# A change to a kernel

A Trainium2 kernel in Tile. Each change is traced through the code before it is run; then its result is given, and at the end why.

## The inputs

From the reference program:

~~~python
D_MODEL = 2048
BATCH = 1
SEQ = 512
DEPTH = 1
N_META = 16
CONV_W = D_MODEL // 2
N_CONV_GROUPS = 16
CONV_K = 3
RWKV_W = D_MODEL // 2
HEAD_N = 64
N_RWKV_HEADS = RWKV_W // HEAD_N
DECAY_LORA = 96
AAA_LORA = 96
GATE_LORA = 256
D_FF = 5632
FFN_K = 3
RMS_EPS = 1e-6
GN_EPS = 64e-5
DECAY_SCALE = math.exp(-0.5)
CONV_COLS = 3 * CONV_W
RWKV_COLS = 3 * RWKV_W + DECAY_LORA + AAA_LORA + GATE_LORA
IN_COLS = CONV_COLS + RWKV_COLS
kernel_name = "hymba_conv_rwkv7_hybrid_layer"
_drawn_inputs = setup_inputs
def setup_inputs(seed: int = 0) -> dict:
    key = jax.random.key(seed)
    ks = jax.random.split(key, 24)
    f32 = jnp.float32
    nrm = lambda k, shape, s: jax.random.normal(k, shape, f32) * s
    d = D_MODEL
    return {
        "x": nrm(ks[0], (BATCH, SEQ, d), 1.0),
        "meta_tokens": nrm(ks[1], (N_META, d), 1.0),
        "g_pre_mix": 1.0 + nrm(ks[2], (d,), 0.05),
        "w_in": nrm(ks[3], (d, IN_COLS), d ** -0.5),
        "conv_w": nrm(ks[4], (CONV_K, CONV_W), CONV_K ** -0.5),
        "mu_rwkv": jax.random.uniform(ks[5], (RWKV_COLS,), f32, 0.1, 0.9),
        "w_decay_up": nrm(ks[6], (DECAY_LORA, RWKV_W), 0.1 * DECAY_LORA ** -0.5),
        "w0": nrm(ks[7], (RWKV_W,), 0.5) - 0.5,
        "a_up": nrm(ks[8], (AAA_LORA, RWKV_W), 0.1 * AAA_LORA ** -0.5),
        "a0": nrm(ks[9], (RWKV_W,), 0.1),
        "g_up": nrm(ks[10], (GATE_LORA, RWKV_W), GATE_LORA ** -0.5),
        "k_k": 0.85 + nrm(ks[11], (RWKV_W,), 0.05),
        "k_a": 1.0 + nrm(ks[12], (RWKV_W,), 0.05),
        "r_k": nrm(ks[13], (N_RWKV_HEADS, HEAD_N), 0.1),
        "ln_x_w": 1.0 + nrm(ks[14], (RWKV_W,), 0.05),
        "ln_x_b": nrm(ks[15], (RWKV_W,), 0.02),
        "w_out": nrm(ks[16], (CONV_W + RWKV_W, d), (CONV_W + RWKV_W) ** -0.5),
        "g_post_mix": 1.0 + nrm(ks[17], (d,), 0.05),
        "g_pre_ffn": 1.0 + nrm(ks[18], (d,), 0.05),
        "w_gate_up": nrm(ks[19], (d, 2 * D_FF), d ** -0.5),
        "conv_ffn": nrm(ks[20], (FFN_K, D_FF), FFN_K ** -0.5),
        "w_down": nrm(ks[21], (D_FF, d), D_FF ** -0.5),
        "g_post_ffn": 1.0 + nrm(ks[22], (d,), 0.05),
    }
def setup_inputs(seed=0):
    import zlib
    import numpy as np
    out = dict(_drawn_inputs(seed))
    spreads = {}
    factors = {'w_decay_up': 8.0,
     'a_up': 3.415,
     'a0': 2.672,
     'k_k': 8.0,
     'ln_x_w': 3.116,
     'ln_x_b': 7.673}
    for name, (base, spread) in spreads.items():
        noise = np.random.default_rng([zlib.crc32(name.encode()), seed]).standard_normal(out[name].shape)
        drawn = base * np.exp(spread * noise) if base else spread * noise
        out[name] = __import__('jax').numpy.asarray(drawn.astype(out[name].dtype))
    for name, factor in factors.items():
        out[name] = (out[name] * factor).astype(out[name].dtype)
    return out
~~~

## The kernel

This version passes the check below. Parts that the changes do not touch are left out, as marked.

~~~python
import heapq
import math
from contextlib import ExitStack, contextmanager
import numpy as np
import concourse.bass as bass
import concourse.tile as tile
from concourse import mybir
F32 = mybir.dt.float32
F32R = mybir.dt.float32r
AF = mybir.ActivationFunctionType
ALU = mybir.AluOpType
AX = mybir.AxisListType
# ... lines 13 to 15 left out
SEQ = 512
META = 16
L = SEQ + META
KT = D // 128
CW = 1024
NP = 8
C = 32
# ... lines 23 to 26 left out
FF = 5632
NF = FF // 128
GF = 4
NG = NF // GF
EPS = 1e-6
GN_EPS = 64e-5
DS = math.exp(-0.5)
COLS = {}
NCOL = 0
for _n, _w in (("g_pre", KT), ("mu", 28), ("w0", NP), ("a0", NP), ("k_k", NP), ("k_a", NP), ("r_k", NP),
               ("lnw", NP), ("lnb", NP), ("conv_w", 3 * NP), ("g_post", KT), ("g_ffn", KT),
               ("conv_ffn", 3 * NF), ("g_post_ffn", KT)):
    COLS[_n] = NCOL
    NCOL += _w
T_WD, T_AD, T_GD, T_K, T_R, T_V, T_CC, T_CH, T_CB = 0, 1, 2, 4, 12, 20, 28, 36, 44
NT_IN = 52
KORD = (0, 1, 2, 3, 4, 5, 6, 8, 9, 10, 11, 12, 13, 14, 15, 7)
HW = 258
HA = 264
D1, D2, D3, F3 = 1.4, 1.5, 2.75, 0.85
NS, NSE, NDE, ND, SD = 3.0, 3.42, 8.0, 8.15, 13.0
PD1, PD2, PD3 = 4.69, 14.27, 1.82
LD, L1, L2, PO, FC = 4.5, 3.2, 3.0, 7.0, 0.68
I1, I2, I3, I4, I5, MD = 2.0, 3.5, 4.0, (29.0, 34.0, 34.0, 34.0), 5.0, 0.75
LAG, LATE = 7, 6
# ... lines 52 to 62 stand in the diff
TRIES = 8
LAND, GAP = 1.2, {"PE": 0.3, "DVE": 0, "ACT": 0, "POOL": 0, "SP": 0}
RANK = dict.fromkeys(("scan", "load", "inv", "ahead", "last", "prep", "lora", "norm", "lorain", "rkv", "conv"), 2)
class Tile:
    def __init__(self, pool, shape, dtype, kw):
        self.pool, self.shape, self.dtype, self.kw = pool, shape, dtype, kw
        self.key = (pool, kw.get("tag", kw.get("name")))
        self.bufs = kw.get("bufs", pool.bufs)
        self.real = None
        self.uses = []
        if pool.space == "dram":
            self.ids = np.arange(shape[0])
        else:
            g = -(-shape[0] // 32)
            self.ids = np.arange(g * int(np.prod(shape[1:]))).reshape([g] + list(shape[1:]))
        self.size = self.ids.size
    def get(self):
        if self.real is None:
            self.real = self.pool.real.tile(self.shape, self.dtype, **self.kw)
        return self.real
class View:
    def __init__(self, tile, ops, parts, ids):
        self.tile, self.ops, self.parts, self.ids = tile, ops, parts, ids
    @property
    def shape(self):
# ... lines 88 to 90 left out
    def __getitem__(self, key):
# ... lines 92 to 96 left out
        else:
            a, b, _ = k[0].indices(parts)
            parts, ids = b - a, ids[(slice(a // 32, -(-b // 32)),) + k[1:]]
        return self.then("__getitem__", (key,), {}, parts, ids)
    def rearrange(self, pattern, **kw):
        if self.tile.pool.space == "dram":
            return self.then("rearrange", (pattern,), kw, self.parts, self.ids)
        sides = []
        for side in pattern.split("->"):
            out, group = [], None
            for w in side.replace("(", " ( ").replace(")", " ) ").split():
                if w == "(":
                    group = []
                elif w == ")":
                    out.append(group)
                    group = None
                elif group is None:
                    out.append([w])
                else:
                    group.append(w)
            sides.append(out)
        size = {}
        for n, group in zip(self.ids.shape, sides[0]):
            known = 1
            for w in group:
                if w in kw:
                    size[w] = kw[w]
                    known *= kw[w]
            for w in group:
                if w not in size:
                    size[w] = n // known
        names = [w for g in sides[0] for w in g]
        ids = self.ids.reshape([size[w] for w in names])
        ids = ids.transpose([names.index(w) for g in sides[1] for w in g])
        ids = ids.reshape([int(np.prod([size[w] for w in g])) for g in sides[1]])
        return self.then("rearrange", (pattern,), kw, self.parts, ids)
    def unsqueeze(self, d):
        return self.then("unsqueeze", (d,), {}, self.parts, np.expand_dims(self.ids, d))
    def to_broadcast(self, shape):
        ids = np.broadcast_to(self.ids, (len(self.ids),) + tuple(shape[1:]))
        return self.then("to_broadcast", (shape,), {}, self.parts, ids)
    def bitcast(self, dtype):
        return self.then("bitcast", (dtype,), {}, self.parts, self.ids)
    def get(self):
        x = self.tile.get()
        for name, args, kw in self.ops:
            x = getattr(x, name)(*args, **kw)
        return x
# ... lines 145 to 150 left out
class Pool:
    def __init__(self, plan, real, bufs, space="sbuf"):
        self.plan, self.real, self.bufs, self.space = plan, real, bufs, space
    def tile(self, shape, dtype, **kw):
        t = Tile(self, shape, dtype, kw)
        return View(t, (), shape[0], t.ids)
class Engine:
    def __init__(self, plan, name, real):
        self.plan, self.name, self.real = plan, name, real
    def __getattr__(self, op):
        def call(*args, **kw):
            if self.plan.on:
                return self.plan.keep(self, op, args, kw)
            real = [x.get() if isinstance(x, View) else x for x in args]
            return getattr(self.real, op)(*real, **{k: x.get() if isinstance(x, View) else x for k, x in kw.items()})
        return call
class Plan:
    def __init__(self, tc):
        self.tc, self.on, self.kept, self.stage, self.rank, self.pe_rank = tc, False, [], 0, 2, 2
        self.head = 0.0
    @contextmanager
    def step(self, rank, pe=None):
        old = self.rank, self.pe_rank
        self.stage += 1
        self.rank, self.pe_rank = rank, rank if pe is None else pe
        yield
        self.rank, self.pe_rank = old
    def keep(self, engine, op, args, kw):
# ... lines 179 to 184 left out
        for a, write in [(a, False) for a in ins] + [(a, True) for a in outs]:
            if isinstance(a, View):
                m = a.mask()
                for j, n, w in a.tile.uses:
                    if (w or write) and n & m and j != x["i"]:
                        x["deps"].add(j)
                a.tile.uses.append((x["i"], m, write))
        self.kept.append(x)
    def slots(self):
        rings, seen = {}, {}
        for x in self.kept:
            for a in [x["out"]] + x["ins"]:
                if isinstance(a, View) and a.tile not in seen and a.tile.pool.space != "dram":
                    seen[a.tile] = True
                    ring = rings.setdefault(a.tile.key, [])
                    if len(ring) < a.tile.bufs:
                        ring.append(a.tile)
# ... lines 202 to 210 left out
    def time(self, x):
# ... lines 212 to 230 left out
        if e == "ACT":
            t = 0.15 + 0.00087 * n if psum else 0.19 + 0.00084 * n
            return t + (0.09 if isinstance(x["kw"].get("scale"), View) or isinstance(x["kw"].get("bias"), View) else 0)
# ... lines 234 to 243 left out
        return 0.155 + 0.00104 * n + (0.06 if isinstance(x["kw"].get("scalar"), View) else 0)
# ... lines 245 to 247 left out
    def two(self, x):
        e = x["engine"].name
        if e == "POOL":
            return x["op"] == "tensor_tensor"
        big = [a for a in x["ins"] if len(a.shape) > 1 and int(np.prod(a.ids.shape)) > 64]
        return e == "DVE" and len(big) > 1 and all(a.tile.pool.space == "sbuf" for a in big)
# ... lines 254 to 261 left out
    def order(self):
        self.slots()
        units, of, last = [], {}, None
        for x in self.kept:
            pe = x["engine"].name == "PE"
            if pe and last and last[-1]["out"].tile is x["out"].tile and last[-1]["stage"] == x["stage"]:
                last.append(x)
                of[x["i"]] = of[last[0]["i"]]
                continue
            units.append([x])
# ... lines 272 to 274 left out
        self.units, self.after = units, [[] for _ in units]
        self.before = [{of[j] for x in xs for j in x["deps"]} - {u} for u, xs in enumerate(units)]
        for u, vs in enumerate(self.before):
            for v in vs:
                self.after[v].append(u)
        self.cost = [sum(self.time(x) for x in xs) for xs in units]
        self.engine = [xs[0]["engine"].name for xs in units]
        self.kind = [0 if e == "SP" else xs[0]["rank"] for e, xs in zip(self.engine, units)]
        first = self.paths()
        best = None
        for _ in range(TRIES):
            began, ends = self.run(list(zip(self.kind, first)))
# ... lines 287 to 295 left out
    def paths(self):
# ... lines 297 to 299 left out
        for u in seq:
            for v in self.after[u]:
                left[v] -= 1
                if not left[v]:
                    seq.append(v)
        fill = [u for u in range(n) if self.kind[u] == FILL]
        then = dict(zip(fill, fill[1:]))
        at = [0.0] * n
        for u in reversed(seq):
            at[u] = min([at[v] - self.lag(u, v) for v in self.after[u]], default=0.0) - self.cost[u]
# ... lines 310 to 312 left out
    def back(self, ends):
        left, ready = [len(a) for a in self.after], [0.0] * len(self.units)
# ... lines 315 to 334 left out
    def run(self, rank):
# ... lines 336 to 339 left out
        free["PE"] = self.head
# ... lines 341 to 346 left out
        for _ in units:
# ... lines 348 to 355 left out
            if e in ("DVE", "POOL") and self.two(x):
                end, two = busy["POOL" if e == "DVE" else "DVE"]
                if two and end > t:
                    aside = [u]
                    while e == "DVE" and go[e] and self.two(units[aside[-1]][0]):
                        aside.append(heapq.heappop(go[e])[1])
                    u = aside.pop() if not self.two(units[aside[-1]][0]) else aside.pop(0)
# ... lines 363 to 365 left out
                    if self.two(x):
# ... lines 367 to 372 left out
            if e == "ACT":
                k = self.TABLE.get(x["kw"].get("func"), 0)
# ... lines 375 to 381 left out
            free[e], busy[e] = start + d, (start + d, self.two(x))
            dma = x["op"] == "dma_start"
            if dma and e == "POOL":
                ring.append((self.land(x, start + d), n))
            end = ring[-1][0] if dma and e == "POOL" else self.land(x, start + d) if dma else start + d + (0.22 if e == "PE" else 0)
            for v in self.after[u]:
# ... lines 388 to 393 left out
    def give(self):
        self.on = False
        with self.tc.manual_schedule():
            for x in self.order():
                getattr(x["engine"], x["op"])(*x["args"], **x["kw"])
        for x in self.kept:
            for a in [x["out"]] + x["ins"]:
                if isinstance(a, View):
                    a.tile.uses = []
        self.kept = []
def hymba(tc, I, out, ysp=None):
    nc = tc.nc
    plan = Plan(tc)
    V, S, G, PE, SP = (Engine(plan, n, e) for n, e in (("DVE", nc.vector), ("ACT", nc.scalar), ("POOL", nc.gpsimd),
                                                       ("PE", nc.tensor), ("SP", nc.sync)))
    ctx = ExitStack()
    def pool(ctx, name, bufs, kind="sbuf"):
        kw = {} if kind == "sbuf" else {"space": PSUM if kind == "psum" else DRAM}
        return Pool(plan, ctx.enter_context(tc.tile_pool(name=name, bufs=bufs, **kw)), bufs, kind)
    cp, ap, wp = pool(ctx, "cp", 1), pool(ctx, "ap", 1), pool(ctx, "wp", 2)
    mp, dp = pool(ctx, "mp", 2, "psum"), pool(ctx, "dp", 1, "dram")
    plan.on = True
# ... lines 416 to 418 left out
    z0 = cp.tile([128, 1], F32, name="z0")
    V.memset(z0, 0.0)
    S.activation(out=z0, in_=z0, func=AF.Copy, scale=1.0)
# ... lines 422 to 427 left out
    def wload(src, into=None):
        raw = wp.tile([128, 2 * HW], F32, name="raw", bufs=3)[:, :512]
        hi, lo = into or (wp.tile([128, 512], F32R, name="whi", bufs=3), wp.tile([128, 512], F32R, name="wlo", bufs=3))
        with plan.step(0.5):
            SP.dma_start(raw, src)
            S.copy(hi, raw)
            V.tensor_tensor(out=lo, in0=raw, in1=hi.bitcast(F32), op=ALU.subtract)
        return hi, lo
    def gemm(src, mov, spans, first=None, into=None, kept=None, parts=1):
        for ku in range(KT // 4):
# ... lines 438 to 441 left out
            for k4 in range(4):
                k = ku * 4 + k4
                ws = slice(k4 * 128, k4 * 128 + 128)
# ... lines 445 to 454 left out
    def fill(g):
        g = iter(g)
        while True:
            with plan.step(2, FILL):
# ... lines 459 to 463 left out
    def split(x, hi, lo, scale=None):
        if scale is None:
            S.copy(hi, x)
            V.tensor_tensor(out=lo, in0=x, in1=hi.bitcast(F32), op=ALU.subtract)
        else:
            S.activation(out=hi, in_=x, func=AF.Copy, scale=scale)
            V.scalar_tensor_tensor(out=lo, in0=x, scalar=scale, in1=hi.bitcast(F32), op0=ALU.mult, op1=ALU.subtract)
    def a_tiles(k, n):
        hi = ap.tile([128, L], F32R, name=f"ahi{k}")
        lo = ap.tile([128, L], F32R, name=f"alo{k}")
        return hi[:, :n], lo[:, :n]
    def rsqrt_guess(m, r, q):
        S.activation(out=r, in_=m, func=AF.Abs_reciprocal_sqrt)
        S.activation(out=q, in_=r, func=AF.Square)
        V.tensor_tensor(out=q, in0=m, in1=q, op=ALU.mult)
    def rms(ss, r, m, q, psp, tag, pb=2, eps=None, o=None):
        n = r.shape[-1]
        ps = psp.tile([128, 512], F32, name="psn", tag=tag, bufs=pb)[:, :n]
        for i, x in enumerate(ss):
            PE.matmul(ps, ones.to_broadcast([128, 128]), x, start=(i == 0), stop=(i == len(ss) - 1))
        if eps is None:
            V.tensor_scalar(out=m, in0=ps, scalar1=1.0 / D, scalar2=EPS, op0=ALU.mult, op1=ALU.add)
        else:
            V.scalar_tensor_tensor(out=m, in0=ps, scalar=1.0 / D, in1=eps, op0=ALU.mult, op1=ALU.add)
        rsqrt_guess(m, r, q)
        V.tensor_scalar(out=q, in0=q, scalar1=-0.5, scalar2=1.5, op0=ALU.mult, op1=ALU.add)
        V.tensor_tensor(out=r if o is None else o, in0=r, in1=q, op=ALU.mult)
    HL = ((0, 264), (264, 528))
    HY = ((0, 258), (258, TY))
    with ExitStack() as ctx1:
        p1, aux, stp = pool(ctx1, "p1", 1), pool(ctx1, "aux", 2, "psum"), pool(ctx1, "st", 2, "psum")
        par[0] = p1.tile([128, NMIX], F32, name="parm")
        SP.dma_start(par[0][:, :KT], I["par"][:, :KT])
# ... lines 497 to 501 left out
        for i in range(3):
            t = p1.tile([128, 2, 2, 64], F32, name=f"SUV{i}")
            G.memset(t, 0.0)
            SUV.append(t)
        AT = p1.tile([128, NC, 2, 2, C], F32, name="AT")
        G.memset(AT, 0.0)
        xs = []
        ss = []
        for k in range(KT):
            xr = p1.tile([128, LP], F32, name="krv"[k % 3], bufs=2)[:, :L]
            SP.dma_start(xr, I["xT"][k])
            if k == 1:
                SP.dma_start(par[0][:, KT:], I["par"][:, KT:NMIX])
                V.tensor_scalar(out=omu[:, :28], in0=par[0][:, COLS["mu"]:COLS["mu"] + 28], scalar1=-1.0, scalar2=1.0,
                                op0=ALU.mult, op1=ALU.add)
                V.tensor_scalar(out=omu[:, 28:], in0=par[0][:, COLS["k_a"]:COLS["k_a"] + NP], scalar1=-1.0, scalar2=1.0,
                                op0=ALU.mult, op1=ALU.add)
            if k == 2:
                V.memset(ones, 1.0)
                SP.dma_start(cst, I["cst"][:, 256:])
                SP.dma_start(par[1], I["par"][:, NMIX:])
            if k == 0:
                first = wload(I["w_in"][0][0])
            hi, lo = a_tiles(k, L)
            split(xr, hi, lo, pc("g_pre", k))
            xs.append((hi, lo))
            sq = p1.tile([128, LP], F32, name=("sg", "al", "t1", "t2", "t3", "Pi")[k if k < 2 else 2 + k % 4])[:, :L]
            S.activation(out=sq, in_=xr, func=AF.Square)
            if k < 2:
                ss.append(sq)
            else:
                (G, V)[k % 2].tensor_tensor(out=ss[k % 2], in0=ss[k % 2], in1=sq, op=ALU.add)
        norm1 = []
        def inproj(t, halves, into=None):
            ps = mp.tile([128, 2, 512], F32, name="mps")
            yield from gemm(I["w_in"][t], xs, [(ps[:, i, :b - a], a, b) for i, (a, b) in enumerate(halves)],
                            first if t == 0 else None, into, None, 1 if t in (T_WD, T_AD) else PARTS)
            return ps
        def evac(ps, t0, o, halves):
            rstd = norm1[0]
            with plan.step(0.6):
                if halves[0][1] - halves[0][0] == halves[1][1] - halves[1][0]:
                    n = halves[0][1] - halves[0][0]
                    a = halves[0][0]
# ... lines 546 to 548 left out
                else:
                    for i, (a, b) in enumerate(halves):
                        V.tensor_tensor(out=o[:, a - t0:b - t0], in0=ps[:, i, :b - a], in1=rstd[:, a:b], op=ALU.mult)
        def shift(ps, mi, o):
# ... lines 553 to 555 left out
            G.memset(zm[:, 0:1], 0.0)
            S.activation(out=zm[:, 1:], in_=z, func=AF.Copy, scale=pc("mu", mi))
            V.scalar_tensor_tensor(out=o, in0=z, scalar=omu[:, mi:mi + 1], in1=zm[:, :L], op0=ALU.mult, op1=ALU.add)
# ... lines 559 to 562 left out
        SP.dma_start(blk, I["cst"][:, 128:256])
# ... lines 564 to 579 left out
        def lora_in(t):
            if t == T_WD:
                wad = p1.tile(xr_shape, F32R, name="XR", bufs=2).rearrange("r c a p h t -> r (c a p h t)")
                wd, ad = inproj(t, HL), inproj(T_AD, HL, [
                    (wad[:, 1024 * i:1024 * i + 512], wad[:, 1024 * i + 512:1024 * i + 1024]) for i in range(KT // 4)])
                for _ in range(KT):
                    next(wd)
# ... lines 587 to 593 left out
                ps0 = yield from wd
                rstd = p1.tile([128, L], F32, name="rstd")
                m, q = p1.tile([128, LP], F32, name="t1"), p1.tile([128, LP], F32, name="t2")
                for a, b in HL:
                    rms([x[:, a:b] for x in ss], rstd[:, a:b], m[:, a:b], q[:, a:b], aux, "aux")
                norm1.append(rstd)
# ... lines 600 to 615 left out
        def lora(P, n):
# ... lines 617 to 620 left out
            raw = []
            for k in range(m // 128):
                raw.append(p1.tile([128, 128], F32, name="lr", bufs=2))
                SP.dma_start(raw[k], I["lora"][P, :, 128 * (n + k):128 * (n + k) + 128])
            yield 0, L1
            for k, x in enumerate(raw):
# ... lines 627 to 629 left out
            for k in range(m // 128):
                x, ws = lox[n + k], slice(128 * k, 128 * k + 128)
# ... lines 632 to 644 left out
        def rkv(P):
            for nm, T in (("k", T_K), ("r", T_R), ("v", T_V)):
                o = p1.tile([128, LP], F32, name=nm, bufs=2)
                G.memset(o[:, L:], 0.0)
                yield from shifted(T + P, o[:, :L])
                st[nm, P] = o
        def prep(P):
# ... lines 652 to 658 left out
            G.memset(sg[:, L:], 0.0)
            SP.dma_start(sg[:, :L], lsp[P][0])
            al = p1.tile([128, LP], F32, name="al")
            G.memset(al[:, L:], 0.0)
            SP.dma_start(al[:, :L], lsp[P][1])
            cs = sg
            for a, b in ((0, 9 * C), (9 * C, LP)):
                V.tensor_tensor_scan(out=cs[:, a:b], data0=smask[:, :b - a], data1=sg[:, a:b], initial=0.0, op0=ALU.mult,
                                     op1=ALU.add)
# ... lines 668 to 785 left out
        def load(s):
            inverses(s, 0)
            yield 0, SD
        def inverse(s):
# ... lines 790 to 793 left out
            H = C // 2
            tb = p1.tile([128, 2 * C * C + C], F32, name="tb")[:NQ]
            bb, tt = tb[:, :C * C + C], tb[:, C * C:]
# ... lines 797 to 901 left out
        def head_norm(P, tags):
# ... lines 903 to 936 left out
            if not ahead:
                g = p1.tile([128, L], F32, name="lo")
                SP.dma_start(g, lsp[P][2])
                V.scalar_tensor_tensor(out=yc, in0=yc, scalar=pc("lnb", P), in1=g, op0=ALU.add, op1=ALU.mult)
                SP.dma_start(ysp[NP + P], yc[:, T0:])
            else:
                o = p1.tile([128, LP], F32, name="k", bufs=2)[:, T0:L]
                V.scalar_tensor_tensor(out=o, in0=yc[:, T0:], scalar=pc("lnb", P), in1=g[:, T0:], op0=ALU.add,
# ... lines 945 to 949 left out
        def conv(j):
# ... lines 951 to 954 left out
            G.tensor_tensor(out=zc, in0=zc, in1=zh, op=ALU.mult)
# ... lines 956 to 958 left out
            S.activation(out=u, in_=zc[:, 0:TY], func=AF.Copy, scale=pc("conv_w", j))
            for i in (1, 2):
                V.scalar_tensor_tensor(out=u, in0=zc[:, i:i + TY], scalar=pc("conv_w", i * NP + j), in1=u,
                                       op0=ALU.mult, op1=ALU.add)
            zb = p1.tile([128, TY], F32, name="z", bufs=2)
            evac(ps, T0, zb, HB)
            (G if j < NP - 1 else V).tensor_tensor(out=u, in0=u, in1=zb, op=ALU.mult)
# ... lines 966 to 971 left out
        def task(name, gen, after, rank):
            tasks.append([rank, name, gen, after, 0.0])
        loras = [("lora", i, n) for i in range(NP) for n in range(3)]
        for P in range(NP):
# ... lines 976 to 981 left out
            if p:
                task(("inv", s), inverse(s), [("prep", P)], 0)
                task(("ahead", s), ahead(s), [("prep", P)] + ([("scan", s - 1)] if s else loras), 0)
                task(("load", s), load(s), [("inv", s)] + ([("half", s - 1)] if s else []), 0)
                task(("scan", s), scan(s), [("ahead", s), ("load", s)] + ([("scan", s - 1)] + ([("norm", s - 2)] if s > 1 else []) if s else []), 0)
# ... lines 987 to 999 left out
        while tasks or any(fills) or cur:
# ... lines 1001 to 1004 left out
            if go:
# ... lines 1006 to 1011 left out
                try:
                    with plan.step(RANK[t[1][0]]):
# ... lines 1014 to 1032 left out
            try:
                with plan.step(RANK[cur[0][0]], FILL):
# ... lines 1035 to 1040 left out
        for i, k in enumerate(KORD):
# ... lines 1042 to 1046 left out
            yf.append(a_tiles(i, 2 * HA))
            ys.append([x[:, :TY] for x in yf[i]])
            split(yr, *ys[i])
        plan.give()
    with ExitStack() as ctx2:
        p2, ps2 = pool(ctx2, "p2", 1), pool(ctx2, "ps2", 1, "psum")
        WB = {"R": 5, "H": 3, "O": 3}
        h = p2.tile([128, KT, TY], F32, name="acc", bufs=1)
        hsp = dp.tile([KT + 1, 128, SEQ], F32, name="hsp")
        def two():
            return p2.tile([128, 2, 258], F32, name="q", bufs=3)
        def small(n=258):
            return two()[:, 0, :n]
        def wide(name="raw"):
            if name == "raw":
                return wp.tile([128, 2 * HW], F32, name="raw", bufs=3)
            return p2.tile([128, 2 * HW], F32, name=name, bufs=1)
        def big(tag, dtype=F32R):
            return p2.tile([128, 1024], dtype, name=tag, bufs=WB[tag])
        def rms2(ss, r, o=None):
            n = r.shape[-1]
            m = small(n)
            rms(ss, r, m, small(n), ps2, "d", o=o)
            return m
        def rms1(i):
            o = ps2.tile([128, 512], F32, name="r1p", tag="d", bufs=2)[:, :HY[i][1] - HY[i][0]]
            with plan.step(0):
                rms2([ss[i], sq[i]], r1[i], o)
            r1[i] = o
        def by_half(t):
            return [t[:, i * HW:i * HW + b - a] for i, (a, b) in enumerate(HY)]
        ss, r1 = by_half(wide("hxh")), by_half(wide("hxl"))
        hs = [a_tiles(m, 2 * HA) for m in range(KT)]
        WIN = ((0, 258), (256, TY))
        sq = [None, None]
        def mixed(x, m, i):
            a, b = HY[i]
            sq[i] = ss[i] if m == 0 else small(b - a)
            with plan.step(0 if m >= KT - 2 else 2):
                S.activation(out=sq[i], in_=x, func=AF.Square)
            if 0 < m < KT - 1:
                G.tensor_tensor(out=ss[i], in0=ss[i], in1=sq[i], op=ALU.add)
            S.activation(out=h[:, m, a:b], in_=x, func=AF.Copy, scale=pc("g_post", m))
        def residual(i):
            a, b = HY[i]
            c, d = WIN[i]
            for m in range(0, KT, 2):
                x, src = h[:, m:m + 2, a:b], I["xT"][m:m + 2, :, T0 + a:T0 + b]
                V.tensor_tensor(out=x, in0=x, in1=r1[i].unsqueeze(1).to_broadcast([128, 2, b - a]), op=ALU.mult)
                for n in range(2):
                    G.dma_start(x[:, n], src[n], accum_op=ALU.add)
                for n in (m, m + 1):
                    with plan.step(1):
                        split(h[:, n, c:d], *act(n, i), pc("g_ffn", n))
                if i:
                    SP.dma_start(hsp[m:m + 2].rearrange("m p t -> p m t"), h[:, m:m + 2, 2:])
# ... lines 1103 to 1110 left out
        H = KT // 2
        def block(n):
            return p2.tile([128, H, 2, 258], F32R, name=f"tt{n}", bufs=1)
        def plus(o, x, y):
            V.tensor_tensor(out=o, in0=x, in1=y, op=ALU.add)
        def less(o, x, y):
            V.tensor_tensor(out=o, in0=x, in1=y, op=ALU.subtract)
        def load(src):
            raw = big("R", F32)
            SP.dma_start(raw, src)
            return raw
        def parted(raw, hi=None, lo=None):
            hi, lo = hi or [big("H")], lo or [big("O")]
            n = 1024 // len(hi)
            for i, x in enumerate(hi):
                S.copy(x, raw[:, i * n:i * n + n])
            n = 1024 // len(lo)
            for i, x in enumerate(lo):
                hn = len(hi) * n // 1024
                hp = hi[0][:, i * n:i * n + n] if len(hi) == 1 else hi[i]
                V.tensor_tensor(out=x, in0=raw[:, i * n:i * n + n], in1=hp.bitcast(F32), op=ALU.subtract)
            def at(parts, c):
                n = 1024 // len(parts)
                return parts[c // n][:, c % n:c % n + 128]
            return lambda c: at(hi, c), lambda c: at(lo, c)
        T2, T3, T4 = (block(n) for n in range(3))
        def sums(j):
            y = [big(n, F32)[:, :TY] for n in ("RR" if j else "HO")]
            for x, k in zip(y, (j, H + j)):
                SP.dma_start(x, ysp[KORD[k]])
            t = two()
# ... lines 1142 to 1148 left out
        plan.head = HEAD
        for m in range(MS):
            plan.on = m >= MP
            for _ in range(JS[m]):
                sums(next(left))
            t = mp.tile([128, 2, 512], F32, name="mps")
            ps = [t[:, i] for i in range(2)]
            run(fill(gemm(I["w_out"][m], ys, [half(ps, i)[0] for i in range(2)])))
            for i in range(2):
                mixed(ps[i][:, :HY[i][1] - HY[i][0]], m, i)
            if m == 1:
                for x, o in zip(yf[:H], y12):
# ... lines 1161 to 1165 left out
        for j in range(H):
            y = again(j, wide()[:, :TY])
# ... lines 1168 to 1174 left out
        def product(raw, x, o=None, start=True):
            o = ps2.tile([128, 512], F32, name="u", bufs=2)[:, :258] if o is None else o
            w = parted(raw)
            for p, q in ((0, 0), (0, 1), (1, 0)):
                with plan.step(2, FILL):
# ... lines 1180 to 1183 left out
        def pair(n):
            a22, a21, a11, a12 = (load(I["w_pair"][n, i]) for i in (3, 2, 0, 1))
            s1 = big("R", F32)
            plus(s1, a21, a22)
            k = two()
# ... lines 1189 to 1196 left out
            c = product(a11, Y11, mp.tile([128, 2, 512], F32, name="mps")[:, 0, :258])
# ... lines 1198 to 1216 left out
        for n, m in enumerate(range(KT - 2, KT)):
            kw = p2.tile([128, KT // 4, 2, 512], F32R, name=f"tt{n}", bufs=1)
            keep = [(kw[:, ku, 0], kw[:, ku, 1]) for ku in range(KT // 4)]
            if n == 0:
                ps = [ps2.tile([128, 512], F32, name="u", bufs=2) for _ in range(2)]
            else:
                t = mp.tile([128, 2, 512], F32, name="mps")
                ps = [t[:, i] for i in range(2)]
            run(fill(gemm(I["w_out"][m - KT + 2 + MS], ys, half(ps, 0), into=keep)))
            mixed(half(ps, 0)[0][0], m, 0)
            last.append((ps, keep))
        for j in range(H):
            for x, o in zip(yf[j], y12[j]):
# ... lines 1230 to 1232 left out
        for m, (ps, keep) in zip(range(KT - 2, KT), last):
# ... lines 1234 to 1242 left out
        rb = wide("rb")
        rw = [rb[:, i * HW:i * HW + 258] for i in range(2)]
# ... lines 1245 to 1254 left out
        def chain(f, zg, up, i0=0, i1=2, s=None):
            s = {} if s is None else s
            z3 = zg.rearrange("p (i t) -> p i t", i=2)[:, i0:i1]
            r3 = rb.rearrange("p (i t) -> p i t", i=2)[:, i0:i1]
            w = slice(256 * i0, 256 * i1)
            def half3(x):
                return x[:, w].rearrange("p (i t) -> p i t", t=256)
            def c0():
                G.tensor_tensor(out=z3[:, :, :258], in0=z3[:, :, :258], in1=r3[:, :, :258], op=ALU.mult)
            def c1():
                if "u" not in s:
                    s["u"] = wide()
                S.activation(out=half3(s["u"]), in_=z3[:, :, 0:256], func=AF.Copy, scale=pc("conv_ffn", f))
            def c2():
                u3 = half3(s["u"])
                for i in (1, 2):
                    V.scalar_tensor_tensor(out=u3, in0=z3[:, :, i:i + 256], scalar=pc("conv_ffn", i * NF + f),
                                           in1=u3, op0=ALU.mult, op1=ALU.add)
# ... lines 1273 to 1281 left out
            def c4():
                if f not in hid:
                    if f % GF < 3:
                        hid[f] = [wp.tile([128, 512], F32R, name=n, bufs=3) for n in ("whi", "wlo")]
                    else:
                        hid[f] = [p2.tile([128, 2 * HW], F32R, name=n, bufs=1)[:, :SEQ] for n in ("hxh", "hxl")]
                split(s["u"][:, w], *[x[:, w] for x in hid[f]])
            return [c0, c1, c2, c3, c4]
        def plain(f, ps, pu):
            zg = wide()
            for i in range(2):
                S.copy(zg[:, i * HW:i * HW + 258], ps[i])
            return chain(f, zg, pu)
        def first(f, n):
            t = mp.tile([128, 2, 512], F32, name="mps")
            u = ps2.tile([128, 512], F32, name="u", bufs=2)
# ... lines 1298 to 1304 left out
        for b in range(4):
            def pair(n):
                return [wp.tile([128, 512], F32R, name=n, bufs=3) for _ in range(2)]
            w0.append(parted(load(I["w_gu"][0, b]), None if b < 3 else pair("whi"), None if b < 3 else pair("wlo")))
        for b in range(4):
            if b % 2 == 0:
                t = p2.tile([128, 2, 2, 1024], F32R, name=f"tt{b // 2}", bufs=1)
            w1.append(parted(load(I["w_gu"][1, b]), [t[:, b % 2, 0]], [t[:, b % 2, 1]]))
        def beside():
            yield from residual(1)
            sb = [wide() for _ in range(2)]
            for j in range(H):
                for n in (2 * j, 2 * j + 1):
                    x = sb[j % 2] if n < 4 and n % 2 == 0 else two().rearrange("p a b -> p (a b)")
                    S.activation(out=x[:, :TY], in_=h[:, n], func=AF.Square)
                    if x is not sb[j % 2]:
                        V.tensor_tensor(out=sb[j % 2][:, :TY], in0=sb[j % 2][:, :TY], in1=x[:, :TY], op=ALU.add)
                yield
            norms.append(sb)
        def normed(o, m, c):
            for i in range(o.shape[1]):
                S.activation(out=o[:, i], in_=h[:, m + i, c:c + 258], func=AF.Copy, scale=pc("g_ffn", m + i))
            return o
        def sums(X2, X3):
            for j in range(0, H, 2):
                x = normed(two(), j, 0)
                t = normed(wide().rearrange("p (a b) -> p a b", a=2), j, 256)
# ... lines 1332 to 1335 left out
                u = normed(two(), H + j, 256)
# ... lines 1337 to 1342 left out
        def last_sum(X2, j, n):
            x = normed(two()[:, :n], H + j, 0)
            t = wide().rearrange("p (a b) -> p a b", a=2)[:, :n]
            V.tensor_tensor(out=t, in0=X2[:, j:j + n, 0].bitcast(F32), in1=X2[:, j:j + n, 1].bitcast(F32), op=ALU.add)
# ... lines 1347 to 1364 left out
        for i, (c, d) in enumerate(HY):
            m2 = rms2([x[:, c:d] for x in sb], rb[:, i * HW + 2 * i:i * HW + 2 * i + d - c])
            SP.dma_start(hsp[KT, :, 256 * i:256 * i + 256], m2[:, 2 - 2 * i:])
        V.tensor_copy(rb[:, HW:HW + 2], rb[:, 256:258])
# ... lines 1369 to 1371 left out
        for f in (2, 3):
            t = mp.tile([128, 2, 512], F32, name="mps")
            ff.append(([t[:, i, :258] for i in range(2)],
                       [ps2.tile([128, 512], F32, name="du"[f - 2], bufs=2)[:, :256] for _ in range(2)]))
            n = 0
            for b in (0, 2, 1, 3):
                w = parted(load(I["w_gu"][f, b]))
# ... lines 1379 to 1390 left out
            chains.append(plain(f, *ff[f]))
# ... lines 1392 to 1394 left out
        acc = p2.tile([128, KT, SEQ], F32, name="acc", bufs=1)
# ... lines 1396 to 1402 left out
        ev = {}
        def at(k, fn, *a):
            ev.setdefault(k, []).append(lambda: fn(*a))
        def seven(f):
            b = len(units)
            s = {}
            def get(n, i):
                s[n] = load(I["w_gu"][f, i])
            def total(e, o, x, y, op):
                e.tensor_tensor(out=s[o], in0=s[x], in1=s[y], op=op)
            def s1():
                s["s1"] = big("R", F32)
                total(V, "s1", "a21", "a22", ALU.add)
            at(b - 6, get, "a22", 3)
            at(b - 5, get, "a21", 2)
            at(b - 4, get, "a11", 0)
            at(b - 2, s1)
            at(b - 2, get, "a12", 1)
            at(b - 1, total, V, "a11", "s1", "a11", ALU.subtract)
            at(b, total, G, "a21", "a22", "a11", ALU.subtract)
            at(b, total, V, "s1", "a12", "a11", ALU.subtract)
            def kept(n):
                def post(o):
                    s[n] = small()
                    S.copy(s[n], o)
                return post
            def p3(o):
                s["zg"] = wide()
                plus(s["zg"][:, HW:HW + 258], o, s["u2"])
            def p7(o):
                s["zu"] = wide()
# ... lines 1434 to 1438 left out
            def unit(raw, x, bank, post, go=False):
                u = {}
                def prep():
                    u["w"] = parted(s[raw])
                def pe():
                    if bank is None:
                        o = ps2.tile([128, 512], F32, name="u", bufs=2)[:, :258]
                    else:
                        if not go:
                            s["xy", bank] = mp.tile([128, 2, 512], F32, name="mps")
                        o = s["xy", bank][:, 0, :258]
# ... lines 1450 to 1457 left out
                units.append((prep, pe, lambda: post(u["o"])))
# ... lines 1459 to 1466 left out
            if f < NF - 1:
                def step(i):
                    if i == 0:
                        s["chain"] = chain(f, s["zg"], s["zu"])
                    s["chain"][i]()
                for i in range(5):
                    at(e - 1 + (i if i < 4 or f % GF else 9), step, i)
            else:
                two = {}
                def begin(i):
                    s["c", i] = chain(f, s["zg"], s["zu"], i, i + 1, two)
# ... lines 1478 to 1486 left out
                ev["rest"] = rest
        def down_pe(g, m, pd, w, a, b, ii):
            for i in ii:
                xs_ = hid[g * GF + i]
                for pi, (p, q) in enumerate(((0, 0), (0, 1), (1, 0))):
                    PE.matmul(pd, w[p](512 * (m % 2) + 128 * i), xs_[q][:, a:b], start=(i == 0 and pi == 0),
                              stop=(i == GF - 1 and pi == 2))
        def add_up(g, m, pd, a, b):
            if g == 0:
                S.copy(acc[:, m, a:b], pd)
            else:
                V.tensor_tensor(out=acc[:, m, a:b], in0=acc[:, m, a:b], in1=pd, op=ALU.add)
        def down(g, n):
            k = len(units)
            u = {}
            def get():
                u["raw"] = load(I["w_down"][g, n])
            at(k - 5, get)
            def prep():
                u["w"] = parted(u["raw"])
            def pe():
                u["o"] = [ps2.tile([128, 512], F32, name="ud"[n % 2], bufs=2) for _ in range(2)]
                for i in range(2):
                    down_pe(g, 2 * n + i, u["o"][i], u["w"], 0, SEQ, range(GF))
            def post():
                for i in range(2):
                    add_up(g, 2 * n + i, u["o"][i], 0, SEQ)
            units.append((prep, pe, post))
        for f in range(4, NF):
            seven(f)
            if f % GF == 0:
                for n in range(KT // 2):
                    down(f // GF - 1, n)
        for i, k in enumerate((0, 1, 2, 3, 4)):
            at(k, chains[3][i])
        for i, j in enumerate(range(J4, H)):
            at(1 + i, last_sum, T2, j, 1)
        for k in range(-6, K0):
            with plan.step(2, FILL):
                if k >= 0:
                    units[k][1]()
            with plan.step(2):
                if k > 0:
                    units[k - 1][2]()
                for e in ev.pop(k, []):
                    e()
                if 0 <= k + 2 < len(units):
                    units[k + 2][0]()
        plan.give()
        with tc.manual_schedule(engines={mybir.EngineType.PE}):
            with tc.manual_schedule(engines={mybir.EngineType.DVE, mybir.EngineType.Activation, mybir.EngineType.Pool}):
                for k in range(K0, len(units)):
                    units[k][1]()
                    units[k - 1][2]()
                    for e in ev.pop(k, []):
# ... lines 1542 to 1627 stand in the diff
    r = {}
    x = np.concatenate([A["meta_tokens"], A["x"][0]], axis=0)
    r["xT"] = x.T.reshape(KT, 128, L)
    def tiles(w):
        k, n = w.shape
        return w.reshape(k // 512, 4, 128, n // 128, 128).transpose(3, 0, 2, 1, 4).reshape(n // 128, k // 512, 128, 512)
    w = A["w_in"]
    o = 3 * CW
    def pad(a, n):
        return np.concatenate([a, np.zeros(a.shape[:-1] + (n - a.shape[-1],), a.dtype)], axis=-1)
    o3 = o + 3 * CW
    cols = [pad(w[:, o3:o3 + 96], 128), pad(w[:, o3 + 96:o3 + 192], 128), w[:, o3 + 192:o3 + 448],
            w[:, o + CW:o + 2 * CW], w[:, o:o + CW], w[:, o + 2 * CW:o + 3 * CW],
            w[:, CW:2 * CW], w[:, 2 * CW:3 * CW], w[:, :CW]]
    r["w_in"] = tiles(np.concatenate(cols, axis=1))
    w = A["w_out"].reshape(KT, 128, D)[list(KORD)].reshape(D, D)
    a, b = 128 * MS, D - 256
    r["w_out"] = tiles(np.concatenate([w[:, :a], w[:, b:]], axis=1))
    r["w_pair"] = w[:, a:b].reshape(2, KT // 2, 128, -1, 2, 128).transpose(3, 4, 0, 2, 1, 5).reshape(-1, 4, 128, 1024)
    r["w_gu"] = A["w_gate_up"].reshape(2, KT // 2, 128, 2, NF, 128).transpose(4, 3, 0, 2, 1, 5).reshape(NF, 4, 128, 1024)
    r["w_down"] = A["w_down"].reshape(NG, GF, 128, KT // 2, 2, 128).transpose(0, 3, 2, 4, 1, 5).reshape(
        NG, KT // 2, 128, 1024)
    def up(w):
        w = w.reshape(-1, NP, 128).transpose(1, 0, 2)
        return np.concatenate([w, np.zeros((NP, 128 - w.shape[1], 128), w.dtype)], axis=1)
# ... lines 1653 to 1674 left out
def kernel(**inputs):
# ... lines 1676 to 1680 left out
    I = {k: nc.dram_tensor(k + "_dram", v.shape, mybir.dt.from_np(v.dtype), kind="ExternalInput").ap()
         for k, v in arrays.items()}
    out = nc.dram_tensor("out_dram", (KT, 128, SEQ), F32, kind="ExternalOutput").ap()
    with tile.TileContext(nc, schedule_with_timeline_sim=True) as tc:
        hymba(tc, I, out)
    r = run_bass_kernel_spmd(nc, [{k + "_dram": v for k, v in arrays.items()}], core_ids=[0])
    got = np.asarray(r.results[0]["out_dram"])
    return np.ascontiguousarray(got.reshape(D, SEQ).T)[None]
~~~

## The check

Each version is built for the chip and then run in the instruction-level simulator with its race detector on. The run must end, and the outputs must be finite and agree with the reference within bounds. A version can fail by a data race, a semaphore race, a deadlock, NaN or inf, wrong values, a read of memory that it has not written, or a refusal by the build. The simulator fills memory that was never written with NaN and refuses most reads of bytes that still belong to an earlier tile. Tile gives a tile its slot at its first write; tiles of one tag take their slots in the order in which the code first writes them, while other ready work may be reordered; a deadlock over slots is found when the kernel is built.

## Change 1, to the kernel above

~~~diff
--- before.py
+++ after.py
@@ -52,11 +52,11 @@
 PARTS = 3
 N1, N2 = 9, 5
 J4 = 6
-N4 = 2
 K0 = 4
 MS = 6
 MP, JS, HEAD = 2, (0, 0, 3, 3, 2, 0), 8.0
-GSUMS = ((0, 4, 8), (0, 2, 4, 8, 10))
+GSUMS = ((0, 4, 8, 12), (0, 4, 8, 12))
+SPLIT, NSQ, HEAD3 = 128, (1, 2), 4.0
 HOP = {"PE": 0.6, "DVE": 0.4, "ACT": 0.4, "POOL": 0.4, "SP": 3.0}
 FILL = 9
 DGE = 2048
@@ -1542,86 +1542,80 @@
                         e()
                     if k + 2 < len(units):
                         units[k + 2][0]()
+        plan.on, plan.head = True, HEAD3
+        with plan.step(1):
             units[-1][2]()
             ev.pop("rest")()
-            assert not ev, ev
-            HS = SEQ // 2
-            wd = []
-            def last_w(n):
-                if n == len(wd):
-                    raw = load(I["w_down"][NG - 1, n])
-                    if n < 2:
-                        wd.append(parted(raw))
-                    else:
-                        two = [a_tiles(2 * n - 4 + i, SEQ) for i in range(2)]
-                        wd.append(parted(raw, *zip(*two)))
-                return wd[n]
-            def last_down(a, b, after):
-                def bank(m):
-                    return ps2.tile([128, 512], F32, name="ud"[m % 2], bufs=2)[:, :b - a]
-                early = {m: bank(m) for m in range(4 if a else 0)}
-                for m in early:
-                    down_pe(NG - 1, m, early[m], last_w(m // 2), a, b, range(GF - 1))
-                for m in range(KT):
-                    pd = early.get(m) or bank(m)
-                    down_pe(NG - 1, m, pd, last_w(m // 2), a, b, range(GF - 1 if m in early else 0, GF))
+        assert not ev, ev
+        LAST = (SPLIT, SEQ), (0, SPLIT)
+        wd = []
+        def last_w(n):
+            if n == len(wd):
+                raw = load(I["w_down"][NG - 1, n])
+                if n < 2:
+                    wd.append(parted(raw))
+                else:
+                    two = [a_tiles(2 * n - 4 + i, SEQ) for i in range(2)]
+                    wd.append(parted(raw, *zip(*two)))
+            return wd[n]
+        hh = [p2.tile([128, H, SEQ], F32, name=f"tt{n}", bufs=1) for n in range(2)]
+        m2 = p2.tile([128, SEQ], F32, name="tt2", bufs=1)
+        ss3 = [wide()[:, :b - a] for a, b in LAST]
+        s3 = [wide()[:, :b - a] for a, b in LAST[:1]]
+        s3.append(p2.tile([128, 2 * HW], F32, name="rb", bufs=1)[:, :SPLIT])
+        r3 = []
+        def some(n):
+            return two().rearrange("p a b -> p (a b)")[:, :n]
+        def last_part(i):
+            a, b = LAST[i]
+            def bank(m):
+                return ps2.tile([128, 512], F32, name="ud"[m % 2], bufs=2)[:, :b - a]
+            def down_some(m, o, ii):
+                for f in ii:
+                    with plan.step(2, FILL):
+                        down_pe(NG - 1, m, o, last_w(m // 2), a, b, (f,))
+            sqs = [ss3[i]]
+            early = {m: bank(m) for m in range(0 if i else 4)}
+            for m in early:
+                down_some(m, early[m], range(GF - 1))
+            for m in range(KT):
+                pd = early.get(m) or bank(m)
+                down_some(m, pd, range(GF - 1 if m in early else 0, GF))
+                with plan.step(0 if m >= KT - 3 else 2):
                     add_up(NG - 1, m, pd, a, b)
-                    after(m)
-            halves = (HS, SEQ), (0, HS)
-            hh = [p2.tile([128, H, SEQ], F32, name=f"tt{n}", bufs=1) for n in range(2)]
-            m2 = p2.tile([128, SEQ], F32, name="tt2", bufs=1)
-            s3_, r3_ = wide(), wide()
-            ss3, r3 = ([t[:, i * HW:i * HW + HS] for i in range(2)] for t in (s3_, r3_))
-            sqs = [None, None]
-            def square(i):
-                a, b = halves[i]
-                def f(m):
                     if i == 0 and m == 2:
-                        V.tensor_scalar(out=z0, in0=acc[:, 0, a:a + 1], scalar1=0.0, scalar2=1.0, op0=ALU.mult,
-                                        op1=ALU.add)
+                        V.tensor_scalar(out=z0, in0=acc[:, 0, a:a + 1], scalar1=0.0, scalar2=1.0, op0=ALU.mult, op1=ALU.add)
                         S.activation(out=z0, in_=z0, func=AF.Abs_reciprocal_sqrt)
-                    if m == 0:
-                        sqs[i] = [ss3[i]]
-                    x = ss3[i] if m == 0 else small(HS)
+                    x = ss3[i] if m == 0 else some(b - a)
                     S.activation(out=x, in_=acc[:, m, a:b], func=AF.Square)
-                    if 0 < m < KT - 1 - i:
+                    if 0 < m < KT - NSQ[i]:
                         G.tensor_tensor(out=ss3[i], in0=ss3[i], in1=x, op=ALU.add)
-                    if m >= KT - 1 - i:
-                        sqs[i].append(x)
+                    if m >= KT - NSQ[i]:
+                        sqs.append(x)
+                with plan.step(1):
                     S.activation(out=acc[:, m, a:b], in_=acc[:, m, a:b], func=AF.Copy, scale=pc("g_post_ffn", m))
-                return f
-            def finish(i, m, n):
-                a, b = halves[i]
-                o = acc[:, m:m + n, a:b]
-                V.tensor_tensor(out=o, in0=o, in1=r3[i].unsqueeze(1).to_broadcast([128, n, HS]), op=ALU.mult)
-                e = G if m in GSUMS[i] else V
-                e.tensor_tensor(out=o, in0=o, in1=hh[m // H][:, m % H:m % H + n, a:b], op=ALU.add)
-            def store(i, m, n):
-                a, b = halves[i]
-                SP.dma_start(out[m:m + n, :, a:b].rearrange("m p t -> p m t"), acc[:, m:m + n, a:b])
-            def rms3(i):
-                n = HS
-                rms(sqs[i], r3[i], small(n), small(n), ps2, "u", eps=m2[:, slice(*halves[i])])
-            last_down(*halves[0], square(0))
-            for m in range(0, KT, 4):
-                SP.dma_start(hh[m // H][:, m % H:m % H + 4], hsp[m:m + 4].rearrange("m p t -> p m t"))
-            SP.dma_start(m2, hsp[KT])
-            S.activation(out=m2, in_=m2, func=AF.Copy, scale=EPS)
-            with tc.manual_schedule(engines={mybir.EngineType.DVE}):
-                second = square(1)
-                def after(m):
-                    second(m)
-                    if m == N4:
-                        rms3(0)
-                    if N4 < m <= N4 + 8:
-                        finish(0, 2 * (m - N4 - 1), 2)
-                        if (m - N4) % 2 == 0:
-                            store(0, 2 * (m - N4 - 2), 4)
-                last_down(*halves[1], after)
-                rms3(1)
+            o = mp.tile([128, 2, 512], F32, name="mps")[:, 0, :b - a]
+            with plan.step(0):
+                rms(sqs, s3[i], some(b - a), some(b - a), ps2, "u", eps=m2[:, a:b], o=o)
+            r3.append(o)
+        def finish(i, m, n):
+            a, b = LAST[i]
+            o = acc[:, m:m + n, a:b]
+            V.tensor_tensor(out=o, in0=o, in1=r3[i].unsqueeze(1).to_broadcast([128, n, b - a]), op=ALU.mult)
+            e = G if m in GSUMS[i] else V
+            e.tensor_tensor(out=o, in0=o, in1=hh[m // H][:, m % H:m % H + n, a:b], op=ALU.add)
+            SP.dma_start(out[m:m + n, :, a:b].rearrange("m p t -> p m t"), o)
+        SP.dma_start(m2, hsp[KT])
+        S.activation(out=m2, in_=m2, func=AF.Copy, scale=EPS)
+        for m in range(0, KT, 4):
+            SP.dma_start(hh[m // H][:, m % H:m % H + 4], hsp[m:m + 4].rearrange("m p t -> p m t"))
+        last_part(0)
+        last_part(1)
+        for i in range(2):
+            with plan.step(1):
                 for m in range(0, KT, 2):
-                    finish(1, m, 2)
-                    store(1, m, 2)
+                    finish(i, m, 2)
+        plan.give()
     ctx.close()
 def layout(np, inp):
     A = {k: np.asarray(v) for k, v in inp.items()}
~~~

### Trace

**Step 1. The diff, in order.**
- Constants: `N4` goes. `GSUMS` becomes `((0, 4, 8, 12), (0, 4, 8, 12))`. `SPLIT, NSQ, HEAD3 = 128, (1, 2), 4.0` are new.
- `plan.on, plan.head = True, HEAD3` is placed outside both partial manual schedules. `units[-1][2]()` and `rest` are now recorded instead of emitted.
- `last_w`: same body (tags R, H, O, `ahi0..11`, `alo0..11`).
- `hh` (tt0, tt1) and `m2` (tt2) keep their tags. `ss3` is two `raw` tiles, `s3` is a third `raw` plus a new `rb`.
- `last_part` replaces `last_down` and `square`: columns (128, 512), then (0, 128). Banks come from `u` and `d`, squares from tag `q`.
- The norm result goes to `mps` in PSUM, not to `raw`.
- `finish` absorbs `store`, and both parts run at the end. `plan.give()` emits all.

**Step 2. Scope and names.** `two` is a dict inside `seven` and a list inside `last_w`, both local, so `some` reaches the outer `def two()`. The `r3` of `chain` is local, so `r3 = []` does not disturb it. `rb` is not rebound: the new tile goes straight into `s3`, so the closures of `rest` keep the old one. The printed uses of `N4` and `HS` are all in the removed block. Nothing dangles.

**Step 3. Recording across the boundary.** Are dependencies on instructions emitted before `plan.on = True` lost? The plan knows only kept instructions, but they are emitted later than every direct one, and Tile still derives its waits at emission. Stale `uses` would matter, but `give` sets `a.tile.uses = []` and direct calls add none. All of `units[k][1]()` up to the last unit has been emitted, so the bank read by `units[-1][2]()` is written. Closed.

**Step 4. Slots of `raw` (3).** Old tiles that can still be live are `zg`, `zu` and `u` of f = 43, all used in the post or `rest`, hence recorded before any new tile. Can a new tile be written while the ring miscounts an old one? That needs an old tile that first appears in `kept` after a new one. New first writes are `ss3[0]` at m = 0 of part 0, `s3[0]` in its norm, then `ss3[1]` at m = 0 of part 1, all after `rest`. The lines of `slots` that add the ring edges are left out, but its visible input order is right. Three new tiles fit three slots even when all live together.

`rb`: the old one is read in `c0` (`r3[:, :, :258]`) of the last chains. The new one is first written by `S.activation(out=r...)` in the second norm, emitted later. Bufs 1 then gives a backward wait only, which Tile derives at emission.

**Step 5. Tag `q` (3 slots, 516 columns).** `some(384)` fits in 516. Part 0: m = 1..14 are added into `ss3[0]`, and m = 15 is appended, so `sqs` has 2 entries. Part 1: m = 1..13 are added, 14 and 15 appended, giving 3 entries and two held `q` slots. The norm then wants two more. `m` takes the third. `q` replaces x14, whose matmul is finished, since `m` itself is computed from `ps`. There is no cycle. Each square is counted once: 1 + 14 + 1 = 16 and 1 + 13 + 2 = 16.

**Step 6. PSUM banks.** `mp` has 2 tiles of 2 banks, `u` 2 and `d` 2: eight in all, unchanged. Part 0 opens m = 0 and 2 in `u`, 1 and 3 in `d`. At m = 4 a `u` bank is needed, and m = 0 is finished by `add_up` earlier in the recorded order. The norm's `psn` uses tag `u` with `bufs=2`, the same key. The two results take one `mps` slot each and stay to the end; old `mps` tiles are last read in unit posts, emitted or recorded before any new one, and no third new one is made.

Accumulation: `down_some` gives each `f` its own step, so one bank's group is several units that may interleave with other groups. `start` is only at i = 0, pi = 0, and `stop` only at i = 3, pi = 2. The early call does 0..2, the later one `range(3, 4)`. All write one tile, so `keep` chains them. The Trainium skill says that a starting matmul clears written bits over its whole bank in its quadrants; every open group has its own bank, so no group clears another's.

**Step 7. Operand legality.** `V.tensor_tensor(out=o, in0=r, in1=q)` now writes fp32 to PSUM from two SBUF inputs. The Trainium skill's PSUM page allows VectorE writes of 4-byte types. `finish` reads `acc` from SBUF and `r3[i]` from PSUM: one PSUM tensor input, within the page's limit of one. The norm's first op reads `ps` and `m2`, again one. In `finish`, GpSimd gets only `acc` and `hh`, both SBUF, for m = 0, 4, 8, 12. Matmuls are 384 or 128 columns, under 512. The DMA of `out` reads `acc` in SBUF.

**Step 8. Sources.** `hid[43]` is filled by halves 0..256 and 256..512, while part 0 reads 128..512. Would a matmul read the unwritten half? The skipped lines hold the halves' order, but a half is written either directly, before anything recorded, or in `rest`, which is recorded whole before `last_part(0)` and whose mask overlaps the reads. `m2` is loaded and scaled before the norms. `hh` arrives in four DMAs of 4 rows: m = 0, 4 to `hh[0]`, 8, 12 to `hh[1]`. `finish` at m = 14 reads `hh[1][:, 6:8]`, loaded by the m = 12 DMA.

**Step 9. `acc` order.** Per m: add, square (ACT), scale in place (ACT), later multiply, add, store. All touch masked columns of one tile, so the rank differences 0, 1 and 2 cannot reorder them. The `z0` probe at m = 2 reads scaled `acc` times 0 plus 1: a table warm-up only. Columns 128..512 and 0..128 cover 512; m = 0..14 by 2 covers 16 rows. `EPS` times `m2` feeds the norm as before.

**Step 10. Deadlock over the joint order.** SP loads have kind 0 and may be hoisted. Could an R load for n = 5 (R has 5 slots) go ahead of the reads of n = 0? Ring edges point to uses earlier in `kept`, so every edge points backwards and the emitted order is topological. `wd[0]` and `wd[1]` hold two H and two O slots of three, and no further H or O tile is asked for. `ahi0..11` replace activation tiles whose last readers are unit matmuls already emitted.

**Step 11. A non-View output in the plan.** `SP.dma_start(out[...]..., o)` is recorded with a DRAM access pattern as its destination, where the printed earlier recorded DMAs write Views. `keep`, `slots` and `give` guard with `isinstance(a, View)`, and the `.tile` comparison in `order` is for PE only. The DMA part of `time` and the body of `land` are left out, so this stays an unseen line.

**Step 12. Weighing.** No race, missing write or wrong index was found. The riskiest new access is the norm result in `mps`, read by all late `finish` calls; it is closed by two slots for two results and by one PSUM input per VectorE instruction. What remains is the cost model's handling of the `out` pattern and the hidden ring lines. A pass is expected.

Verdict before the run: it passes the check (chance of passing: 85 in 100).

### Result

The version passed the check.

## Why change 1 passed

A near version read memory that it had not written, or went out of bounds:

~~~text
RuntimeError: Attempt to read data for sbuf tensor tt2_27525 (id: 3072) accessed memory that's potentially conflicting with
  - tt2_13731 (line 81, 
~~~

From that version to this one:

~~~diff
--- before.py
+++ after.py
@@ -1606,9 +1606,9 @@
             e.tensor_tensor(out=o, in0=o, in1=hh[m // H][:, m % H:m % H + n, a:b], op=ALU.add)
             SP.dma_start(out[m:m + n, :, a:b].rearrange("m p t -> p m t"), o)
-        last_part(0)
+        SP.dma_start(m2, hsp[KT])
+        S.activation(out=m2, in_=m2, func=AF.Copy, scale=EPS)
         for m in range(0, KT, 4):
             SP.dma_start(hh[m // H][:, m % H:m % H + 4], hsp[m:m + 4].rearrange("m p t -> p m t"))
-        SP.dma_start(m2, hsp[KT])
-        S.activation(out=m2, in_=m2, func=AF.Copy, scale=EPS)
+        last_part(0)
         last_part(1)
         for i in range(2):
~~~

The easiest place to break was `m2`, the tile of tag `tt2`. `last_part(i)` ends in `rms(..., eps=m2[:, a:b], o=o)`, whose `scalar_tensor_tensor` reads `m2` as `in1`. The plan makes dependencies in recording order: `keep` adds an edge only to uses already in `a.tile.uses`. A load recorded after that read would be ordered behind it.

Here `SP.dma_start(m2, hsp[KT])` and the `S.activation(out=m2, ..., scale=EPS)` are recorded before `last_part(0)`, so the norm depends on both writes.

The near version recorded `last_part(0)` first. Its first norm then read `m2` before any write. The message says a read of `tt2_27525` touched bytes conflicting with `tt2_13731`. The only new `tt2` tile is `m2`. The older one is an earlier tile, which `block(2)` makes under that tag. The deciding rule comes from the code (`keep`) and the message: for most reads, those that the simulator checks, the bytes of a tile must be written before the first recorded read of them.

The `hh` loads also moved, but their reader `finish` is recorded after both parts in either version, so they do not bear on the fault. Columns 128 to 512 and 0 to 128 of `m2` are both covered by the one whole-row load.

On a chip. No chip run of this version is shown, and a pass in the simulator leaves that open.

The trace in hindsight. The forecast was right. Step 8 decided it with "`m2` is loaded and scaled before the norms", the property the near version lacks, though it quoted no line and step 12 ranked the `mps` result as riskier.



The pass settles, for the build and simulator, step 11's doubt about the plain `out` access pattern in `time` and `land`, step 4's about the unseen ring lines of `slots`, and step 8's about the halves of `hid[43]`. Those three rested on left-out lines. Step 10's claim on the last readers of `ahi0..11` also leaned on unit code that is partly left out.

To carry over. When a directly emitted tail is moved into a recorded plan whose dependencies follow recording order, check for each tile loaded by DMA, especially one reusing a tag of an earlier tile, that its load is recorded before the first helper call that reads it, including reads through an argument such as `eps`.
